# A change to a kernel

A Trainium2 kernel in Tile. Each change is traced through the code before it is run; then its result is given, and at the end why.

## The inputs

From the reference program:

~~~python
D_MODEL = 2048
BATCH = 1
SEQ = 512
DEPTH = 1
DEC_BATCH = 8
DEC_SEQ = 16
PAST_LEN = 512
CHUNK = 64
HEAD_DIM = 128
GDN_HEADS = 8
GDN_CONV = 4
SWA_HEADS = 8
SWA_KV_HEADS = 2
SWA_GROUP = SWA_HEADS // SWA_KV_HEADS
WINDOW = 128
D_FF = 5632
FFN_CONV = 3
N_MOD = 6
EPS = 1e-6
GDN_WIDTH = GDN_HEADS * HEAD_DIM
SWA_WIDTH = SWA_HEADS * HEAD_DIM
KV_WIDTH = SWA_KV_HEADS * HEAD_DIM
QKV_D_WIDTH = 3 * GDN_WIDTH
MIX_WIDTH = GDN_WIDTH + SWA_WIDTH
IN_WIDTH = QKV_D_WIDTH + GDN_WIDTH + 2 * GDN_HEADS + SWA_WIDTH + 2 * KV_WIDTH
kernel_name = 'hybrid_gdn_swa_convffn_stream_step'
_drawn_inputs = setup_inputs
def setup_inputs(seed: int = 0) -> dict:
    key = jax.random.key(seed)
    kit = iter(jax.random.split(key, 40))
    f32 = jnp.float32
    def nrm(shape, scale=1.0):
        return jax.random.normal(next(kit), shape, f32) * scale
    dt = jnp.exp(jax.random.uniform(next(kit), (DEPTH, GDN_HEADS), f32, math.log(1e-3), math.log(1e-1)))
    return {
        'x_prompt': nrm((BATCH, SEQ, D_MODEL)),
        'x_sample': nrm((DEC_BATCH, DEC_SEQ, D_MODEL)),
        'state_conv_qkv': nrm((DEPTH, DEC_BATCH, GDN_CONV - 1, QKV_D_WIDTH)),
        'state_delta': nrm((DEPTH, DEC_BATCH, GDN_HEADS, HEAD_DIM, HEAD_DIM), 0.1),
        'cache_swa_k': nrm((DEPTH, DEC_BATCH, WINDOW, SWA_KV_HEADS, HEAD_DIM)),
        'cache_swa_v': nrm((DEPTH, DEC_BATCH, WINDOW, SWA_KV_HEADS, HEAD_DIM)),
        'state_ffn_conv': nrm((DEPTH, DEC_BATCH, FFN_CONV - 1, 2 * D_FF)),
        'c_prompt': nrm((BATCH, D_MODEL)),
        'c_sample': nrm((DEC_BATCH, D_MODEL)),
        'ada_w': nrm((DEPTH, D_MODEL, N_MOD * D_MODEL), 0.5 * D_MODEL ** -0.5),
        'ada_b': nrm((DEPTH, N_MOD * D_MODEL), 0.1),
        'norm1_w': 1.0 + nrm((DEPTH, D_MODEL), 0.05),
        'norm2_w': 1.0 + nrm((DEPTH, D_MODEL), 0.05),
        'w_in': nrm((DEPTH, D_MODEL, IN_WIDTH), D_MODEL ** -0.5),
        'conv_qkv_w': nrm((DEPTH, GDN_CONV, QKV_D_WIDTH), GDN_CONV ** -0.5),
        'a_log': jnp.log(jax.random.uniform(next(kit), (DEPTH, GDN_HEADS), f32, 1.0, 16.0)),
        'dt_bias': dt + jnp.log(-jnp.expm1(-dt)),
        'gdn_norm_w': 1.0 + nrm((DEPTH, HEAD_DIM), 0.05),
        'q_norm_w': 1.0 + nrm((DEPTH, HEAD_DIM), 0.05),
        'k_norm_w': 1.0 + nrm((DEPTH, HEAD_DIM), 0.05),
        'sinks': nrm((DEPTH, SWA_HEADS), 0.5),
        'w_o': nrm((DEPTH, MIX_WIDTH, D_MODEL), MIX_WIDTH ** -0.5),
        'w_up': nrm((DEPTH, D_MODEL, 2 * D_FF), D_MODEL ** -0.5),
        'ffn_conv_w': nrm((DEPTH, FFN_CONV, 2 * D_FF), FFN_CONV ** -0.5),
        'ffn_conv_b': nrm((DEPTH, 2 * D_FF), 0.02),
        'w_down': nrm((DEPTH, D_FF, D_MODEL), D_FF ** -0.5),
    }
def setup_inputs(seed=0):
    import zlib
    import numpy as np
    out = dict(_drawn_inputs(seed))
    spreads = {}
    factors = {'gdn_norm_w': 7.27, 'q_norm_w': 28.155, 'sinks': 64.0, 'ffn_conv_b': 8.0}
    for name, (base, spread) in spreads.items():
        noise = np.random.default_rng([zlib.crc32(name.encode()), seed]).standard_normal(out[name].shape)
        drawn = base * np.exp(spread * noise) if base else spread * noise
        out[name] = __import__('jax').numpy.asarray(drawn.astype(out[name].dtype))
    for name, factor in factors.items():
        out[name] = (out[name] * factor).astype(out[name].dtype)
    return out
~~~

## The kernel

This version passes the check below. Parts that the changes do not touch are left out, as marked.

~~~python
import numpy as np
import concourse.bass as bass
import concourse.tile as tile
from concourse import mybir
F32 = mybir.dt.float32
F32R = mybir.dt.float32r
I32 = mybir.dt.int32
AF = mybir.ActivationFunctionType
ALU = mybir.AluOpType
AX = mybir.AxisListType
PSUM = bass.MemoryType.PSUM
P = 128
DM = 2048
KC = 16
NT = 640
HALF = 320
NB = 8
TS = 16
# ... lines 19 to 23 left out
MAGIC = 1597463007.0
C_ID, C_UP, C_UD, C_BD, C_AB = 0, 128, 256, 384, 512
C_MP, C_MD, C_LV, C_BM = 0, 128, 256, 256 + 128 * NLEV
C_END = C_BM + 8
# ... lines 28 to 33 stand in the diff
    def __init__(self, tc, d, o):
        self.tc, self.nc, self.d, self.o = tc, tc.nc, d, o
    def rsqrt(self, pool, v, y, shape, tag, eng=None):
        e = self.nc.vector
# ... lines 38 to 42 left out
        for _ in range(3):
# ... lines 44 to 46 left out
    def run(self):
        tc = self.tc
        with tc.tile_pool(name="cst", bufs=1) as cp, \
             tc.tile_pool(name="act", bufs=1) as ap, \
             tc.tile_pool(name="wgt", bufs=3) as wp, \
             tc.tile_pool(name="psm", bufs=2, space=PSUM) as pm:
            self.cp, self.ap, self.wp, self.pm = cp, ap, wp, pm
            self.consts()
            with tc.tile_pool(name="psx", bufs=4, space=PSUM) as px:
                self.px = px
# ... lines 57 to 59 left out
    def consts(self):
        nc, cp, d = self.nc, self.cp, self.d
        self.ident = cp.tile([P, P], F32, name="ident")
        nc.gpsimd.dma_start(out=self.ident, in_=d["cab"][:, C_ID:C_ID + P])
        self.ones = cp.tile([P, P], F32, name="ones")
        nc.gpsimd.memset(self.ones, 1.0)
        self.cS = cp.tile([P, KC, 32], F32, name="cS")
        self.adab = cp.tile([P, 96], F32, name="adab")
        nc.gpsimd.dma_start(out=self.adab, in_=d["adab"])
        self.nw = cp.tile([P, 2, KC], F32, name="nw")
        nc.gpsimd.dma_start(out=self.nw, in_=d["nw"])
        self.mod = cp.tile([P, 24, 4, 9], F32, name="mod")
        self.A = [cp.tile([P, KC, 9], F32, name=f"A{i}") for i in range(2)]
    def new_acts(self, nm):
        out = []
        for k in range(KC):
            hi = self.ap.tile([P, NT], F32R, tag=f"ah{k}", name=f"{nm}h{k}")
            lo = self.ap.tile([P, NT], F32R, tag=f"al{k}", name=f"{nm}l{k}")
            out.append((hi, lo))
        return out
    def split_act(self, src, hi, lo):
        nc = self.nc
        nc.scalar.copy(out=hi, in_=src)
        nc.vector.tensor_tensor(out=lo, in0=src, in1=hi.bitcast(F32), op=ALU.subtract)
    def raw(self, src, w=1024):
        t = self.wp.tile([P, 1024], F32, tag="raw", name="raw", bufs=self.RAWB)
        self.nc.sync.dma_start(out=t[:, 0:w], in_=src)
        return t
    RAWB = 3
    UB = 3
    def unit(self, raw, half):
        nc = self.nc
        hi = self.wp.tile([P, 4, P], F32R, tag="hi", name="whi", bufs=self.UB)
        lo = self.wp.tile([P, 4, P], F32R, tag="lo", name="wlo", bufs=self.UB)
        src = raw[:, half * 512:(half + 1) * 512].rearrange("p (k m) -> p k m", k=4)
        nc.scalar.copy(out=hi, in_=src)
        nc.vector.tensor_tensor(out=lo, in0=src, in1=hi.bitcast(F32), op=ALU.subtract)
        return hi, lo
    def mm_unit(self, ps, hi, lo, acts, first, last):
        nc = self.nc
        n = len(acts)
        for k in range(n):
            xh, xl = acts[k]
            seq = ((hi, xh), (hi, xl), (lo, xh))
            for i, (w, x) in enumerate(seq):
                for s in range(2):
# ... lines 106 to 111 stand in the diff
    def block(self, src, acts):
        ps, pv = self.main_ps()
        for r in range(2):
            raw = self.raw(src[:, r])
            for h in range(2):
# ... lines 117 to 137 stand in the diff
        m = self.mod[:, cg]
        nc.vector.tensor_reduce(out=m, in_=pt[:, :, :, 0:9].rearrange("p c j b -> p c b j"), axis=AX.X,
                                op=ALU.add)
        nc.vector.tensor_tensor(out=m, in0=m,
                                in1=self.adab[:, 4 * cg:4 * cg + 4].unsqueeze(2).to_broadcast([P, 4, 9]),
                                op=ALU.add)
        part, g = divmod(cg, 4)
        if part in (1, 4):
            i = 0 if part == 1 else 1
            a = self.A[i][:, 4 * g:4 * g + 4, :]
            nc.vector.tensor_scalar(out=a, in0=m, scalar1=1.0, scalar2=None, op0=ALU.add)
            nc.vector.tensor_tensor(out=a, in0=a,
                                    in1=self.nw[:, i, 4 * g:4 * g + 4].unsqueeze(2).to_broadcast([P, 4, 9]),
                                    op=ALU.mult)
    def modv(self, part, kc):
        return self.mod[:, 4 * part + kc // 4, kc % 4, :]
    def row_rstd(self, pool, acc, rB):
        nc, px = self.nc, self.px if self.px else None
        pq = self.misc_ps()
# ... lines 157 to 167 left out
        p1 = self.misc_ps()
        p2 = self.misc_ps()
# ... lines 170 to 172 left out
        nc.scalar.copy(out=rB[:, 0:512], in_=p1)
        nc.scalar.copy(out=rB[:, 512:640], in_=p2[:, 0:P])
    def misc_ps(self):
        if self.px:
            return self.px.tile([P, 512], F32, tag="ps", name="misc")
        return self.pm2.tile([P, 2, 512], F32, tag="mm2", name="misc2")[:, 0]
    def modulate(self, pool, x, rB, i, kc, hi, lo):
        nc = self.nc
        A, sh = self.A[i][:, kc], self.modv(3 * i, kc)
        t = pool.tile([P, NT], F32, tag="hx", name="hx", bufs=2)
        nc.vector.tensor_tensor(out=t, in0=x, in1=rB, op=ALU.mult)
        h = pool.tile([P, NT], F32, tag="hh", name="hh", bufs=2)
# ... lines 185 to 187 left out
        def bc(v):
            return v[:, 1:9].rearrange("p (s b) -> p s b", s=2).unsqueeze(3).to_broadcast([P, 2, 4, TS])
        nc.gpsimd.tensor_tensor(out=hd, in0=td, in1=bc(A), op=ALU.mult)
        nc.gpsimd.tensor_tensor(out=hd, in0=hd, in1=bc(sh), op=ALU.add)
# ... lines 192 to 199 stand in the diff
            xs = []
            acc = p0.tile([P, NT], F32, name="ss_acc")
            for k in range(KC):
                x = p0.tile([P, NT], F32, tag=f"x{k}", name=f"x{k}")
                nc.sync.dma_start(out=x, in_=d["xT"][:, k])
                xs.append(x)
# ... lines 206 to 222 stand in the diff
        rv = raw[:, 0:256].rearrange("p (k m) -> p k m", k=KC)
        st = pool.tile([P, KC, 48], F32R, name="ab_st")
        nc.gpsimd.memset(st.bitcast(F32), 0.0)
        nc.scalar.copy(out=st[:, :, 0:16], in_=rv)
        nc.vector.tensor_tensor(out=st[:, :, 32:48], in0=rv, in1=st[:, :, 0:16].bitcast(F32), op=ALU.subtract)
        ps, pv = self.main_ps()
        for k in range(KC):
            for i in range(2):
                for s in range(2):
                    nc.tensor.matmul(out=pv[s][0:48], lhsT=st[:, k, :],
                                     rhs=self.h[k][i][:, s * HALF:(s + 1) * HALF],
                                     start=k == 0 and i == 0, stop=k == KC - 1 and i == 1)
        a48 = pool.tile([48, NT], F32, name="a48")
        pp, pd = ps_halves(ps)
        nc.scalar.copy(out=a48[:, 0:512].rearrange("p (s c) -> p s c", s=2), in_=pp[0:48])
        nc.scalar.copy(out=a48[:, 512:640].rearrange("p (s b t) -> p s b t", s=2, t=TS), in_=pd[0:48])
        pt = px.tile([P, 512], F32, tag="ps", name="ab_pt")
        for t in range(5):
            nc.tensor.matmul(out=pt[:, 16 * t:16 * t + 16], lhsT=a48[:, t * P:(t + 1) * P],
                             rhs=self.sel[0:48, :], start=True, stop=True)
        abt = pool.tile([P, 5, 16], F32, name="abt")
        nc.vector.tensor_copy(out=abt, in_=pt[:, 0:80].rearrange("p (t c) -> p t c", c=16))
        def tl(nm):
# ... lines 246 to 266 left out
        nc.scalar.activation(out=nx, in_=nx, func=AF.Exp)
        v.tensor_scalar(out=nx, in0=nx, scalar1=1.0, scalar2=None, op0=ALU.add)
        v.reciprocal(out=b, in_=nx)
        gm = pool.tile([P, 8, 8], F32, name="gm")
        v.tensor_tensor(out=gm, in0=self.bm.unsqueeze(2).to_broadcast([P, 8, 8]),
                        in1=g[:, 4, :].unsqueeze(1).to_broadcast([P, 8, 8]), op=ALU.mult)
        cab = pool.tile([P, C_AB], F32, name="cab")
        nc.gpsimd.dma_start(out=cab, in_=d["cab"])
        pg = px.tile([P, 512], F32, tag="ps", name="ab_pg")
        gp = g[:, 0:4, :].rearrange("p t h -> p (t h)")
        for (lo, n, w, r) in ((0, 32, cab[:, C_UP:C_UP + P], gp), (32, 8, cab[:, C_UD:C_UD + P], g[:, 4, :]),
                              (40, 32, self.ones, gp), (72, 8, cab[:, C_BD:C_BD + P], g[:, 4, :]),
                              (80, 64, self.ones, gm.rearrange("p b h -> p (b h)"))):
            nc.tensor.matmul(out=pg[:, lo:lo + n], lhsT=w, rhs=r, start=True, stop=True)
# ... lines 281 to 293 left out
        pr = px.tile([P, 512], F32, tag="ps", name="ab_pr")
# ... lines 295 to 300 left out
    def conv_block(self, ps, blk, dst):
# ... lines 302 to 305 left out
        pp, pd = ps_halves(ps)
        nc.gpsimd.memset(ext[:, 0:3], 0.0)
        st = self.xp.tile([P, 8, 3], F32, tag="cst", name="cst", bufs=2)
        nc.gpsimd.dma_start(out=st, in_=self.d["cst"][blk])
        nc.gpsimd.tensor_copy(out=ed[:, :, 0:3], in_=st)
        nc.scalar.copy(out=ext[:, 3:515].rearrange("p (s c) -> p s c", s=2), in_=pp)
        nc.scalar.copy(out=ed[:, :, 3:19].rearrange("p (s b) t -> p s b t", s=2), in_=pd)
# ... lines 313 to 326 left out
        nc, gp, v, g = self.nc, self.gp, self.nc.vector, self.nc.gpsimd
# ... lines 328 to 354 left out
    def expand(self, xc):
        nc, gp = self.nc, self.gp
        bmb = self.bm.unsqueeze(1).unsqueeze(3).to_broadcast([P, 5, 8, TS])
        out = []
        for a in range(2):
# ... lines 360 to 362 left out
            out.append(o)
        return out
    def inverse(self, LT, nbr, X, XT, nt=4):
        nc, px, gp = self.nc, self.px, self.gp
        def ps():
            return px.tile([P, 512], F32, tag="ps", name="inv_ps")[:, 0:nt * P].rearrange("p (t c) -> p t c", c=P)
# ... lines 369 to 388 left out
    def gdn_a(self, h, kq, vT):
        nc, px, gp, v = self.nc, self.px, self.gp, self.nc.vector
        def bank(nm):
            return px.tile([P, 512], F32, tag="ps", name=nm)
# ... lines 393 to 404 left out
        nc.gpsimd.tensor_copy(out=kqd[:, :, 0, :], in_=kq[:, 4, 0, :].rearrange("p (b t) -> p b t", t=TS))
        nc.gpsimd.tensor_tensor(out=kqd[:, :, 1, :], in0=kq[:, 4, 1, :].rearrange("p (b t) -> p b t", t=TS),
# ... lines 407 to 413 left out
        def sqsum(ps, out, n):
            sq = gp.tile([P, NT], F32, tag="t25", name="sq", bufs=1)
            nc.scalar.activation(out=sq[:, 0:n * P], in_=ps[:, 0:n * P], func=AF.Square)
            v.tensor_reduce(out=out, in_=sq[:, 0:n * P].rearrange("p (t c) -> p t c", c=P), axis=AX.X, op=ALU.add)
        pq = bank("pq")
        tr(lambda t: kq[:, t, 1, :], 4, pq)
        sqsum(pq, ss[:, 1, 0:4], 4)
        pk = bank("pk")
        tr(lambda t: kq[:, t, 0, :], 4, pk)
        sqsum(pk, ss[:, 0, 0:4], 4)
        pd = bank("pd")
        tr(lambda t: (kq[:, 4, 0, :], kq[:, 4, 1, :], vT[:, 512:640])[t], 3, pd)
        sqsum(pd, ss[:, :, 4], 2)
# ... lines 427 to 436 left out
        tr(lambda t: vT[:, t * P:(t + 1) * P], 4, pv)
# ... lines 438 to 442 left out
        v.tensor_scalar(out=kd[:, 4], in0=pd[:, 0:P], scalar1=sc[:, 0, 4:5], scalar2=None, op0=ALU.mult)
        v.tensor_scalar(out=vb[:, 4], in0=pd[:, 256:384], scalar1=self.beta[:, 4, h:h + 1], scalar2=None,
                        op0=ALU.mult)
        LQ = gp.tile([P, 2, 5, P], F32, tag="LQ", name="LQ", bufs=2)
        for t0, n in ((0, 2), (2, 2), (4, 1)):
            pl = bank("pl")
            for t in range(t0, t0 + n):
                nc.tensor.matmul(out=pl[:, (t - t0) * 256:(t - t0 + 1) * 256], lhsT=kq[:, t, 0, :],
                                 rhs=kq[:, t].rearrange("p a c -> p (a c)"), start=True, stop=True)
# ... lines 452 to 458 left out
        return kq, LQ, xc, kd, vb, qg, kqd, sc, r
    def gdn_b(self, h, kq, LQ, xc, kd, vb, qg, kqd, sc, r):
        nc, px, gp, v = self.nc, self.px, self.gp, self.nc.vector
        nbr, nbgr = sc[:, 1], sc[:, 2]
        def bank(nm):
            return px.tile([P, 512], F32, tag="ps", name=nm)
# ... lines 465 to 467 left out
        def sqsum(ps, out, n):
            sq = gp.tile([P, 512], F32, tag="sqb", name="sqb", bufs=1)
            nc.scalar.activation(out=sq[:, 0:n * P], in_=ps[:, 0:n * P], func=AF.Square)
            v.tensor_reduce(out=out, in_=sq[:, 0:n * P].rearrange("p (t c) -> p t c", c=P), axis=AX.X, op=ALU.add)
# ... lines 472 to 474 left out
        oT = gp.tile([P, NT], F32, tag="oT", name="oT", bufs=1)
        gw = self.hw[:, 0:1]
        def finish(po, n, tl, tag):
# ... lines 478 to 488 left out
            on = gp.tile([P, 4, P], F32, tag="sqb", name="on", bufs=1)[:, 0:n]
            v.tensor_tensor(out=on, in0=po[:, 0:w].rearrange("p (t c) -> p t c", c=P),
                            in1=y.unsqueeze(2).to_broadcast([P, n, P]), op=ALU.mult)
            pt = bank("pt")
            tr(lambda t: on[:, t], n, pt)
            return pt
# ... lines 495 to 509 left out
        nc.scalar.copy(out=vn, in_=pvn[:, 0:P])
        pod = bank("pod")
        nc.tensor.matmul(out=pod[:, 0:P], lhsT=kqs[:, 1].rearrange("p b t -> p (b t)"), rhs=self.ident,
                         start=True, stop=False)
        nc.tensor.matmul(out=pod[:, 0:P], lhsT=LQ[:, 1, 4, :], rhs=vn, start=False, stop=True)
        v.tensor_tensor(out=S0, in0=S0, in1=self.eglb[:, :, h].unsqueeze(2).to_broadcast([P, 8, P]), op=ALU.mult)
        for q in range(2):
            vm = gp.tile([P, 4, P], F32, tag="vm", name="vm", bufs=1)
            nc.gpsimd.tensor_tensor(out=vm, in0=vn.unsqueeze(1).to_broadcast([P, 4, P]),
                                    in1=self.bm[:, 4 * q:4 * q + 4].unsqueeze(2).to_broadcast([P, 4, P]),
                                    op=ALU.mult)
            pu = bank("pu")
            nc.tensor.matmul(out=pu, lhsT=kd[:, 4], rhs=vm.rearrange("p b c -> p (b c)"), start=True, stop=True)
            v.tensor_tensor(out=S0[:, 4 * q:4 * q + 4], in0=S0[:, 4 * q:4 * q + 4],
                            in1=pu.rearrange("p (b c) -> p b c", c=P), op=ALU.add)
        nc.sync.dma_start(out=self.o["sdel"][h], in_=S0)
        pt = finish(pod, 1, 4, "d")
        nc.scalar.activation(out=halves(oT)[1], in_=pt[:, 0:P].rearrange("p (s b t) -> p s b t", s=2, t=TS),
# ... lines 528 to 530 left out
        for t in range(4):
            if S is None:
                rt = vb[:, 0]
            else:
                p1 = bank("p1")
                nc.tensor.matmul(out=p1[:, 0:P], lhsT=kq[:, t, 0, :], rhs=S, start=True, stop=True)
# ... lines 537 to 542 left out
            nc.scalar.copy(out=vt, in_=p2[:, 0:P])
# ... lines 544 to 546 left out
            if S is None:
# ... lines 548 to 552 left out
            nc.tensor.matmul(out=po[:, t * P:(t + 1) * P], lhsT=LQ[:, 1, t, :], rhs=vt, start=S is None, stop=True)
            S = Sn
        nc.sync.dma_start(out=self.o["pdel"][h], in_=S)
        pt = finish(po, 4, 0, "")
        nc.scalar.activation(out=halves(oT)[0], in_=pt.rearrange("p (s c) -> p s c", s=2), func=AF.Copy, scale=gw)
# ... lines 558 to 567 stand in the diff
        sq = sp.tile([P, 5, P], F32, tag="t2", name="ksq", bufs=1)
        pb = [px.tile([P, 512], F32, tag="ps", name="kps") for _ in range(2)]
        def pv(t):
            return pb[t // 4][:, (t % 4) * P:(t % 4 + 1) * P]
        for t in range(5):
            nc.tensor.transpose(out=pv(t), in_=kr[:, t], identity=self.ident)
        nc.scalar.activation(out=sq[:, 0:4], in_=pb[0].rearrange("p (t c) -> p t c", c=P), func=AF.Square)
        nc.scalar.activation(out=sq[:, 4], in_=pb[1][:, 0:P], func=AF.Square)
        v.tensor_reduce(out=ss, in_=sq, axis=AX.X, op=ALU.add)
        v.tensor_scalar(out=ss, in0=ss, scalar1=1.0 / P, scalar2=EPS, op0=ALU.mult, op1=ALU.add)
        self.rsqrt(sp, ss, y, [P, 5], "kr")
        for t in range(5):
            v.tensor_scalar(out=kn[:, t], in0=pv(t), scalar1=y[:, t:t + 1], scalar2=None, op0=ALU.mult)
        pc = [px.tile([P, 512], F32, tag="ps", name="kpt") for _ in range(2)]
        for t in range(5):
            nc.tensor.transpose(out=pc[t // 4][:, (t % 4) * P:(t % 4 + 1) * P], in_=kn[:, t], identity=self.ident)
        kT = sp.tile([P, NT], F32, tag="kT", name="kT", bufs=1)
        nc.scalar.activation(out=kT[:, 0:512], in_=pc[0], func=AF.Copy, scale=self.hw[:, 2:3])
        nc.scalar.activation(out=kT[:, 512:640], in_=pc[1][:, 0:P], func=AF.Copy, scale=self.hw[:, 2:3])
        nc.gpsimd.dma_start(out=self.o["pk"][:, kv], in_=kT[:, 384:512])
        nc.gpsimd.dma_start(out=self.o["sk"][:, kv, :, 112:128],
                            in_=kT[:, 512:640].rearrange("p (b t) -> p b t", t=TS))
        kw = sp.tile([P, NT], F32, tag="kw", name="kw", bufs=2)
        nc.gpsimd.tensor_scalar(out=kw, in0=kT, scalar1=self.hw[:, 1:2], scalar2=None, op0=ALU.mult)
# ... lines 592 to 601 stand in the diff
            for m in range(4):
                c = (4 * g + m) * 64
                w = P if c < 448 else 64
                nc.tensor.transpose(out=pb[0:w, m * P:(m + 1) * P], in_=vT[:, c:c + w], identity=self.ident)
            if g == 0:
                nc.scalar.copy(out=V[:, 0:4], in_=pb.rearrange("p (m c) -> p m c", c=P))
            else:
                nc.scalar.copy(out=V[:, 4:7], in_=pb[:, 0:384].rearrange("p (m c) -> p m c", c=P))
                nc.scalar.copy(out=V[0:64, 7], in_=pb[0:64, 384:512])
        Vn = sp.tile([P, P], F32, tag="Vn", name="Vn", bufs=2)
        nc.gpsimd.tensor_copy(out=Vn, in_=vT[:, 512:640])
        nc.gpsimd.dma_start(out=self.o["pv"][:, kv, :], in_=V[:, 6])
        return V, Vn
    def swa_rq(self, sp, q):
        nc, px, v = self.nc, self.px, self.nc.vector
        ss = sp.tile([P, 8], F32, tag="qss", name="qss", bufs=1)
        y = sp.tile([P, 8], F32, tag="qy", name="qy", bufs=2)
        for g in range(2):
            pb = px.tile([P, 512], F32, tag="ps", name="qps")
            for m in range(4):
                nc.tensor.transpose(out=pb[:, m * P:(m + 1) * P], in_=q[:, 4 * g + m], identity=self.ident)
            sq = sp.tile([P, 512], F32, tag="t2", name="qsq", bufs=1)
            nc.scalar.activation(out=sq, in_=pb, func=AF.Square)
            v.tensor_reduce(out=ss[:, 4 * g:4 * g + 4], in_=sq.rearrange("p (t c) -> p t c", c=P), axis=AX.X,
# ... lines 626 to 643 left out
    def swa_pair(self, sp, p, q, kw, V):
        nc, px, v = self.nc, self.px, self.nc.vector
        kv = p // 2
# ... lines 647 to 650 left out
        for c2 in range(4):
            pb = px.tile([P, 512], F32, tag="ps", name="sps")
            for c in (2 * c2, 2 * c2 + 1):
                lo = max(0, 128 - 64 * c)
                o = (c % 2) * 192
                nc.tensor.matmul(out=pb[:, o + lo:o + 192], lhsT=q[:, c],
                                 rhs=kw[kv][:, (c - 2) * 64 + lo:c * 64 + 64], start=True, stop=True)
                v.scalar_tensor_tensor(out=s[:, c, lo:192], in0=pb[:, o + lo:o + 192], scalar=rq[:, c:c + 1],
                                       in1=self.alip[:, p, lo:192], op0=ALU.mult, op1=ALU.add)
        self.softmax(sp, s, self.snk[:, p:p + 1])
        stg = [sp.tile([P, 512], F32, tag=f"t{i}", name=f"stg{i}", bufs=1) for i in range(2)]
        for g in range(2):
            pa = px.tile([P, 4, P], F32, tag="ps", name="pta")
            pb = px.tile([P, 4, P], F32, tag="ps", name="ptb")
            A = sp.tile([P, 4, P], F32, tag="t3", name="pA", bufs=1)
            B = sp.tile([64, 4, P], F32, tag="pB", name="pB", bufs=1)
            for m in range(4):
                c = 4 * g + m
                if c >= 2:
                    nc.tensor.transpose(out=pa[:, m], in_=s[:, c, 0:128], identity=self.ident)
                elif c == 1:
                    nc.tensor.transpose(out=pa[0:64, m], in_=s[:, c, 64:128], identity=self.ident)
                nc.tensor.transpose(out=pb[0:64, m], in_=s[:, c, 128:192], identity=self.ident)
            if g == 0:
                nc.scalar.copy(out=A[:, 2:4], in_=pa[:, 2:4])
                nc.scalar.copy(out=A[0:64, 1], in_=pa[0:64, 1])
            else:
                nc.scalar.copy(out=A, in_=pa)
            v.tensor_copy(out=B, in_=pb[0:64])
            po = px.tile([P, 4, 2, 64], F32, tag="ps", name="pos")
            for m in range(4):
                c = 4 * g + m
                out = po[:, m].rearrange("p a t -> p (a t)")
                if c >= 2:
                    nc.tensor.matmul(out=out, lhsT=V[kv][:, c - 2, :], rhs=A[:, m], start=True, stop=False)
                elif c == 1:
                    nc.tensor.matmul(out=out, lhsT=V[kv][0:64, 0, :], rhs=A[0:64, m], start=True, stop=False)
                nc.tensor.matmul(out=out, lhsT=V[kv][0:64, c, :], rhs=B[:, m], start=c == 0, stop=True)
            for i in range(2):
                nc.scalar.copy(out=stg[i][:, 256 * g:256 * g + 256].rearrange("p (c t) -> p c t", t=64),
# ... lines 691 to 694 left out
    def swa_dec(self, sp, qd, kw, Vn):
        nc, px, v, d = self.nc, self.px, self.nc.vector, self.d
        rq = self.swa_rq(sp, qd.rearrange("p b h t -> p b (h t)"))
        s = sp.tile([P, 8, 192], F32, tag="s", name="sd", bufs=1)
        for b in range(8):
            kc = sp.tile([P, 2, P], F32, tag="kc", name="kc", bufs=2)
            nc.gpsimd.dma_start(out=kc, in_=d["kcT"][:, :, b, :])
            nc.gpsimd.tensor_scalar(out=kc, in0=kc, scalar1=self.hw[:, 1:2], scalar2=None, op0=ALU.mult)
            pb = px.tile([P, 512], F32, tag="ps", name="sdp")
            for kv in range(2):
                lhs = qd[:, b, 4 * kv:4 * kv + 4, :].rearrange("p h t -> p (h t)")
                nc.tensor.matmul(out=pb[64 * kv:64 * kv + 64, 0:128], lhsT=lhs, rhs=kc[:, kv], start=True, stop=True)
                nc.tensor.matmul(out=pb[64 * kv:64 * kv + 64, 128:144], lhsT=lhs,
                                 rhs=kw[kv][:, 512 + b * TS:512 + b * TS + TS], start=True, stop=True)
# ... lines 709 to 711 left out
        st = sp.tile([P, 8, P], F32, tag="qp", name="std", bufs=2)
        for g in range(2):
            pa = px.tile([P, 4, P], F32, tag="ps", name="dta")
            pb = px.tile([P, 4, P], F32, tag="ps", name="dtb")
            A = sp.tile([P, 4, P], F32, tag="t3", name="dA", bufs=1)
            B = sp.tile([64, 4, P], F32, tag="pB", name="dB", bufs=1)
            for m in range(4):
                nc.tensor.transpose(out=pa[:, m], in_=s[:, 4 * g + m, 0:128], identity=self.ident)
                nc.tensor.transpose(out=pb[0:TS, m], in_=s[:, 4 * g + m, 128:144], identity=self.ident)
            nc.scalar.copy(out=A, in_=pa)
            v.tensor_copy(out=B[0:TS], in_=pb[0:TS])
            Vb = sp.tile([TS, 4, 2, P], F32, tag="Vb", name="Vb", bufs=1)
            for m2 in range(2):
                pn = px.tile([P, 2, 2, P], F32, tag="ps", name="dpn")
                for m in range(2):
                    c = (4 * g + 2 * m2 + m) * TS
                    for kv in range(2):
                        nc.tensor.transpose(out=pn[0:TS, m, kv], in_=Vn[kv][:, c:c + TS], identity=self.ident)
                v.tensor_copy(out=Vb[:, 2 * m2:2 * m2 + 2], in_=pn[0:TS])
            nc.gpsimd.dma_start(out=self.o["sv"][4 * g:4 * g + 4, 112:128].rearrange("b t k d -> t b k d"), in_=Vb)
            po = px.tile([P, 4, P], F32, tag="ps", name="dpo")
            for m in range(4):
# ... lines 734 to 736 left out
                for kv in range(2):
                    out = po[:, m, 64 * kv:64 * kv + 64]
                    nc.tensor.matmul(out=out, lhsT=vc[:, kv], rhs=A[:, m, 64 * kv:64 * kv + 64],
                                     start=True, stop=False)
                    nc.tensor.matmul(out=out, lhsT=Vb[:, m, kv, :], rhs=B[0:TS, m, 64 * kv:64 * kv + 64],
                                     start=False, stop=True)
            nc.scalar.copy(out=st[:, :, 64 * g:64 * g + 64].rearrange("p h (b t) -> p h b t", t=TS),
                           in_=po.rearrange("p b (h t) -> p h b t", t=TS))
        for hf in range(2):
            nc.gpsimd.dma_start(out=self.om[:, :, hf * HALF + 256:hf * HALF + 320].rearrange("h p c -> p h c"),
                                in_=st[:, :, 64 * hf:64 * hf + 64])
    def phase1(self):
        nc, tc, d, cp = self.nc, self.tc, self.d, self.cp
# ... lines 750 to 764 stand in the diff
            self.snk = c1.tile([P, 5], F32, name="snk")
            nc.gpsimd.dma_start(out=self.snk, in_=d["snk"])
            self.hw = c1.tile([P, 3], F32, name="hw")
            nc.gpsimd.dma_start(out=self.hw, in_=d["hw"])
            self.adt = c1.tile([P, 16], F32, name="adt")
            nc.gpsimd.dma_start(out=self.adt, in_=d["adt"])
            self.sel = c1.tile([48, 16], F32, name="sel")
            nc.gpsimd.dma_start(out=self.sel, in_=d["sel"])
            self.convw = c1.tile([P, 24, 4], F32, name="convw")
            nc.gpsimd.dma_start(out=self.convw, in_=d["convw"])
            for nm in ("beta", "gc", "ngc", "egl", "ekd", "nbg"):
                setattr(self, nm, c1.tile([P, 5, 8], F32, name=nm))
            self.eglb = c1.tile([P, 8, 8], F32, name="eglb")
            nc.gpsimd.dma_start(out=self.o["sk"][:, :, :, 0:112], in_=d["kcT"][:, :, :, 16:128])
# ... lines 779 to 796 stand in the diff
                    for i in range(2):
                        ps = self.block(d["win"][4 + 2 * p + i], self.h)
                        pp, pd = ps_halves(ps)
# ... lines 800 to 807 stand in the diff
                self.xp, self.gp = xp, gp
                for h in range(8):
                    kq = kp.tile([P, 5, 2, P], F32, tag="kq", name="kq", bufs=3)
                    vT = kp.tile([P, NT], F32, tag="vT", name="vT", bufs=1)
                    for i in range(3):
                        ps = self.block(d["win"][12 + 3 * h + i], self.h)
                        if i < 2:
                            s = 1 - i
                            dst = (kq[:, 0:4, s, :], kq[:, 4, s, :].rearrange("p (b t) -> p b t", t=TS))
                        else:
# ... lines 818 to 829 stand in the diff
                        self.gdn_b(7, *st)
                    z = xp.tile([P, NT], F32, tag="ext", name="z", bufs=2)
                    ol = xp.tile([P, NT], F32, tag="ctm", name="ol", bufs=2)
                    nc.sync.dma_start(out=ol, in_=self.od[h])
                    nc.scalar.activation(out=z.rearrange("p (s c) -> p s c", s=2), in_=ps[:, :, 0:HALF], func=AF.Silu)
                    nc.vector.tensor_tensor(out=z, in0=z, in1=ol, op=ALU.mult)
                    nc.sync.dma_start(out=self.od[h], in_=z)
    def phase2(self):
        nc, tc, d = self.nc, self.tc, self.d
        v = nc.vector
        self.px = None
        with tc.tile_pool(name="xres", bufs=1, reuse_waits="tile") as xr, \
             tc.tile_pool(name="psm2", bufs=2, space=PSUM) as pm2:
            self.pm2 = pm2
            xs = []
            for k in range(KC):
# ... lines 846 to 852 stand in the diff
                    nc.sync.dma_start(out=t, in_=self.od[k] if k < 8 else self.om[k - 8])
                    self.split_act(t, *mix[k])
                acc = pa.tile([P, NT], F32, name="acc2")
                for f in range(KC):
                    ps = self.block(d["wo"][f], mix)
                    self.resid(pa, xs[f], ps, 2, f)
                    if f == 0:
                        nc.scalar.activation(out=acc, in_=xs[f], func=AF.Square)
                    else:
# ... lines 862 to 867 stand in the diff
                for k in range(KC):
                    self.modulate(pa, xs[k], rB, 1, k, *self.h[k])
            with tc.tile_pool(name="ffn", bufs=1, reuse_waits="tile") as fp:
                self.ffn(fp, xs)
            for f in range(KC):
                nc.sync.dma_start(out=self.o["yT"][:, f], in_=xs[f])
    def resid(self, pool, x, ps, part, f):
        nc, v = self.nc, self.nc.vector
        gm = self.modv(part, f)
        pp, pd = ps_halves(ps)
        xp, xd = halves(x)
        v.scalar_tensor_tensor(out=xp, in0=pp, scalar=gm[:, 0:1], in1=xp, op0=ALU.mult, op1=ALU.add)
        t = pool.tile([P, 2, 4, TS], F32, tag="rst", name="rst", bufs=2)
        v.tensor_tensor(out=t, in0=pd, in1=gm[:, 1:9].rearrange("p (s b) -> p s b", s=2).unsqueeze(3)
                        .to_broadcast([P, 2, 4, TS]), op=ALU.mult)
        nc.gpsimd.tensor_tensor(out=xd, in0=xd, in1=t, op=ALU.add)
    def ffn(self, fp, xs):
# ... lines 885 to 889 left out
        def up(i):
            ub = []
            for j in range(2):
                blk = 2 * i + j
                ps = self.block(d["wup"][blk], self.h)
                ext = fp.tile([P, 658], F32, tag="fext", name="fext", bufs=2)
                tmp = fp.tile([P, 658], F32, tag="ftm", name="ftm", bufs=2)
                st = fp.tile([P, 18], F32, tag="fst", name="fst", bufs=4)
                ed = ext[:, 514:658].rearrange("p (b t) -> p b t", t=18)
                pp, pd = ps_halves(ps)
                nc.gpsimd.memset(ext[:, 0:2], 0.0)
                nc.gpsimd.dma_start(out=st[:, 0:16], in_=d["fst"][blk])
                nc.gpsimd.tensor_copy(out=ed[:, :, 0:2], in_=st[:, 0:16].rearrange("p (b t) -> p b t", t=2))
                nc.scalar.copy(out=ext[:, 2:514].rearrange("p (s c) -> p s c", s=2), in_=pp)
                nc.scalar.copy(out=ed[:, :, 2:18].rearrange("p (s b) t -> p s b t", s=2), in_=pd)
# ... lines 905 to 915 left out
                ub.append(tmp)
            m = fp.tile([P, NT], F32, tag="fm", name="fm", bufs=1)
# ... lines 918 to 924 left out
            hi = fp.tile([P, NT], F32R, tag="mh", name="mh", bufs=6)
            lo = fp.tile([P, NT], F32R, tag="ml", name="ml", bufs=6)
            self.split_act(m, hi, lo)
            acts[i] = (hi, lo)
        def down(g):
            a = [acts.pop(G * g + k) for k in range(G)]
            for f2 in range(8):
                raw = self.raw(d["wdn"][g, f2])
                for q in range(2):
                    f = 2 * f2 + q
                    ps, pv = self.main_ps2(f)
                    hi, lo = self.unit(raw, q)
                    self.mm_unit(pv, hi, lo, a, True, True)
# ... lines 938 to 945 left out
    def main_ps2(self, f):
# ... lines 947 to 949 left out
            ps = self.pm.tile([P, 2, 512], F32, tag="mm", name="mmd")
        return ps, [ps[:, s, 0:HALF] for s in range(2)]
# ... lines 952 to 961 left out
def consts_np():
    f = np.float32
    cm = np.zeros((P, C_END), f)
    ca = np.zeros((P, C_AB), f)
    i, j = np.arange(P)[:, None], np.arange(P)[None, :]
    same = i // TS == j // TS
# ... lines 968 to 1054 left out
~~~

## The check

Each version is built for the chip and then run in the instruction-level simulator with its race detector on. The run must end, and the outputs must be finite and agree with the reference within bounds. A version can fail by a data race, a semaphore race, a deadlock, NaN or inf, wrong values, a read of memory that it has not written, or a refusal by the build. The simulator fills memory that was never written with NaN and refuses most reads of bytes that still belong to an earlier tile. Tile gives a tile its slot at its first write; tiles of one tag take their slots in the order in which the code first writes them, while other ready work may be reordered; a deadlock over slots is found when the kernel is built.

## Change 1, to the kernel above

~~~diff
--- before.py
+++ after.py
@@ -28,6 +28,14 @@
 def halves(t):
     v = t.rearrange("p (s c) -> p s c", s=2)
     return v[:, :, 0:256], v[:, :, 256:320].rearrange("p s (b t) -> p s b t", t=TS)
+def ps_evac(nc, ps, outp, outd):
+    if isinstance(ps, list):
+        for s in range(2):
+            nc.scalar.copy(out=outp[:, s], in_=ps[s][:, 0:256])
+            nc.scalar.copy(out=outd[:, s], in_=ps[s][:, 256:320].rearrange("p (b t) -> p b t", t=TS))
+    else:
+        nc.scalar.copy(out=outp, in_=ps[:, :, 0:256])
+        nc.scalar.copy(out=outd, in_=ps[:, :, 256:320].rearrange("p s (b t) -> p s b t", t=TS))
 def ps_halves(ps):
     return ps[:, :, 0:256], ps[:, :, 256:320].rearrange("p s (b t) -> p s b t", t=TS)
 class Kern:
@@ -106,6 +114,18 @@
                     nc.tensor.matmul(out=ps[s], lhsT=w[:, k, :], rhs=x[:, s * HALF:(s + 1) * HALF],
                                      start=first and k == 0 and i == 0,
                                      stop=last and k == n - 1 and i == 2)
+    def ada_run(self, cgs):
+        for cg in cgs:
+            yield from self.ada(cg)
+    def fill(self, n):
+        self.credit += n
+        while self.credit >= 1:
+            self.credit -= 1
+            if self.filler is not None and next(self.filler, self) is self:
+                self.filler = None
+    credit = 0.0
+    filler = None
+    rate = 0.0
     def main_ps(self):
         ps = self.pm.tile([P, 2, 512], F32, tag="mm", name="mm")
         return ps, [ps[:, s, 0:HALF] for s in range(2)]
@@ -117,21 +137,26 @@
                 u = 2 * r + h
                 hi, lo = self.unit(raw, h)
                 self.mm_unit(pv, hi, lo, acts[4 * u:4 * u + 4], u == 0, u == 3)
+                self.fill(self.rate)
         return ps
     def ada(self, cg):
-        nc, d, px = self.nc, self.d, self.px
-        ps = px.tile([P, 512], F32, tag="ps", name="ada_ps")
-        for r in range(8):
-            raw = self.raw(d["adaw"][cg, r])
-            for q in range(2):
-                kc = 2 * r + q
-                j = kc % 4
+        nc, d = self.nc, self.d
+        ps = self.misc_ps()
+        for q4 in range(4):
+            raw = []
+            for r in range(2):
+                t = self.arp.tile([P, 1024], F32, tag="araw", name="araw")
+                nc.sync.dma_start(out=t, in_=d["adaw"][cg, 2 * q4 + r])
+                raw.append(t)
+            for j in range(4):
+                kc = 4 * q4 + j
                 nc.tensor.matmul(out=ps[32 * j:32 * j + 32, :], lhsT=self.cS[:, kc, :],
-                                 rhs=raw[:, q * 512:(q + 1) * 512], start=kc < 4, stop=kc >= 12,
+                                 rhs=raw[j // 2][:, (j % 2) * 512:(j % 2 + 1) * 512], start=kc < 4, stop=kc >= 12,
                                  tile_position=(0, 32 * j))
-        sb = self.wp.tile([P, 1024], F32, tag="raw", name="ada_sb", bufs=self.RAWB)[:, 0:512]
+            yield
+        sb = self.arp.tile([P, 512], F32, tag="asb", name="ada_sb", bufs=1)
         nc.scalar.copy(out=sb, in_=ps)
-        pt = px.tile([P, 4, 4, 32], F32, tag="ps", name="ada_pt")
+        pt = self.misc_ps().rearrange("p (a j c) -> p a j c", a=4, j=4)
         for c in range(4):
             nc.tensor.transpose(out=pt[:, c].rearrange("p j c -> p (j c)"), in_=sb[:, c * P:(c + 1) * P],
                                 identity=self.ident)
@@ -192,8 +217,8 @@
         self.split_act(h, hi, lo)
     def phase0(self):
         nc, tc, d = self.nc, self.tc, self.d
-        with tc.tile_pool(name="p0", bufs=1) as p0:
-            self.ep = p0
+        with tc.tile_pool(name="p0", bufs=1) as p0, tc.tile_pool(name="ar0", bufs=6) as arp:
+            self.arp = arp
             cT = p0.tile([P, KC, 32], F32, name="cT")
             nc.sync.dma_start(out=cT, in_=d["cT"])
             nc.scalar.activation(out=self.cS, in_=cT, func=AF.Silu)
@@ -206,17 +231,29 @@
                 if k == 0:
                     nc.scalar.activation(out=acc, in_=x, func=AF.Square)
                 else:
-                    sq = p0.tile([P, NT], F32, tag="sq", name="sq", bufs=2)
+                    sq = p0.tile([P, NT], F32, tag="sq", name="sq", bufs=1)
                     nc.scalar.activation(out=sq, in_=x, func=AF.Square)
                     nc.vector.tensor_tensor(out=acc, in0=acc, in1=sq, op=ALU.add)
             rB = p0.tile([P, NT], F32, name="rB")
             self.row_rstd(p0, acc, rB)
             self.h = self.new_acts("h")
+            early = []
+            for i in range(3):
+                if i < 2:
+                    early.append(self.main_ps()[1])
+                else:
+                    early.append([self.misc_ps()[:, 0:HALF] for _ in range(2)])
             for g in range(4):
-                self.ada(g)
-                self.ada(4 + g)
+                for _ in self.ada_run((g, 4 + g)):
+                    pass
                 for k in range(4 * g, 4 * g + 4):
                     self.modulate(p0, xs[k], rB, 0, k, *self.h[k])
+                for i in range(3):
+                    raw = self.wp.tile([P, 1024], F32, tag="raw", name="raw", bufs=self.RAWB)
+                    nc.sync.dma_start(out=raw[:, 0:512], in_=d["win"][i, :, g // 2, (g % 2) * 512:(g % 2 + 1) * 512])
+                    hi, lo = self.unit(raw, 0)
+                    self.mm_unit(early[i], hi, lo, self.h[4 * g:4 * g + 4], g == 0, g == 3)
+            self.early = early
     def ab(self, pool):
         nc, d, px = self.nc, self.d, self.px
         raw = self.raw(d["wab"], 256)
@@ -558,10 +595,9 @@
         nc.sync.dma_start(out=self.od[h], in_=oT)
     def swa_norm_k(self, sp, kv, ps):
         nc, px, v = self.nc, self.px, self.nc.vector
-        pp, pd = ps_halves(ps)
         kr = sp.tile([P, 5, P], F32, tag="t0", name="kr", bufs=1)
-        nc.scalar.copy(out=kr[:, 0:4].rearrange("p (s t) c -> p s (t c)", s=2), in_=pp)
-        nc.scalar.copy(out=kr[:, 4].rearrange("p (s b t) -> p s b t", s=2, t=TS), in_=pd)
+        ps_evac(nc, ps, kr[:, 0:4].rearrange("p (s t) c -> p s (t c)", s=2),
+                kr[:, 4].rearrange("p (s b t) -> p s b t", s=2, t=TS))
         ss = sp.tile([P, 5], F32, tag="kss", name="kss", bufs=1)
         y = sp.tile([P, 5], F32, tag="ky", name="ky", bufs=1)
         kn = sp.tile([P, 5, P], F32, tag="t1", name="kn", bufs=1)
@@ -592,10 +628,9 @@
         return kw
     def swa_v(self, sp, kv, ps):
         nc, px = self.nc, self.px
-        pp, pd = ps_halves(ps)
         vT = sp.tile([P, NT], F32, tag="t3", name="svT", bufs=1)
-        nc.scalar.copy(out=vT[:, 0:512].rearrange("p (s c) -> p s c", s=2), in_=pp)
-        nc.scalar.copy(out=vT[:, 512:640].rearrange("p (s b t) -> p s b t", s=2, t=TS), in_=pd)
+        ps_evac(nc, ps, vT[:, 0:512].rearrange("p (s c) -> p s c", s=2),
+                vT[:, 512:640].rearrange("p (s b t) -> p s b t", s=2, t=TS))
         V = sp.tile([P, 8, P], F32, tag="V2", name="V2", bufs=2)
         for g in range(2):
             pb = px.tile([P, 512], F32, tag="ps", name="vps")
@@ -750,15 +785,7 @@
         self.gcd = tc.dram_tile([40, P], F32, name="gcd")
         self.od = tc.dram_tile([8, P, NT], F32, name="od")
         self.om = tc.dram_tile([8, P, NT], F32, name="om")
-        ada_left = list(range(8, 24))
-        ada_left = [8, 9, 10, 11, 12, 13, 14, 15, 16, 17, 18, 19, 20, 21, 22, 23]
-        cnt = [0]
-        def filler():
-            cnt[0] += 1
-            if cnt[0] % 2 == 0 and ada_left:
-                self.ada(ada_left.pop(0))
         with tc.tile_pool(name="c1", bufs=1) as c1, tc.tile_pool(name="kqp", bufs=1) as kp:
-            self.ep = c1
             self.cmat = c1.tile([P, C_END], F32, name="cmat")
             nc.gpsimd.dma_start(out=self.cmat, in_=d["cmat"])
             self.bm = self.cmat[:, C_BM:C_BM + 8]
@@ -779,18 +806,20 @@
             nc.gpsimd.dma_start(out=self.o["sv"][:, 0:112], in_=d["cv"][:, 16:128])
             with tc.tile_pool(name="abp", bufs=1, reuse_waits="tile") as abp:
                 self.ab(abp)
-            with tc.tile_pool(name="swa", bufs=1, reuse_waits="tile") as sp:
+            with tc.tile_pool(name="swa", bufs=1, reuse_waits="tile") as sp, \
+                 tc.tile_pool(name="ar1", bufs=3, reuse_waits="tile") as arp:
                 self.alip = sp.tile([P, 4, 192], F32, name="alip")
                 nc.gpsimd.dma_start(out=self.alip, in_=d["alip"])
                 self.alid = sp.tile([P, 144], F32, name="alid")
                 nc.gpsimd.dma_start(out=self.alid, in_=d["alid"])
                 kw, V = [], []
+                self.arp = arp
+                self.filler = self.ada_run(range(8, 16))
+                self.rate = 32 / 36.0
                 for kv in range(2):
-                    kw.append(self.swa_norm_k(sp, kv, self.block(d["win"][kv], self.h)))
-                    filler()
-                for kv in range(2):
-                    V.append(self.swa_v(sp, kv, self.block(d["win"][2 + kv], self.h)))
-                    filler()
+                    kw.append(self.swa_norm_k(sp, kv, self.early[kv]))
+                V.append(self.swa_v(sp, 0, self.early[2]))
+                V.append(self.swa_v(sp, 1, self.block(d["win"][3], self.h)))
                 qd = sp.tile([P, 8, 8, TS], F32, name="qd")
                 for p in range(4):
                     q = sp.tile([P, 8, 2, 64], F32, tag="qp", name="qp", bufs=2)
@@ -800,8 +829,8 @@
                         nc.scalar.copy(out=q[:, :, i, :].rearrange("p (s c) t -> p s c t", s=2),
                                        in_=pp.rearrange("p s (c t) -> p s c t", t=64))
                         nc.scalar.copy(out=qd[:, :, 2 * p + i, :].rearrange("p (s b) t -> p s b t", s=2), in_=pd)
-                        filler()
                     self.swa_pair(sp, p, q.rearrange("p c a t -> p c (a t)"), kw, [x[0] for x in V])
+                self.fill(1e3)
                 self.swa_dec(sp, qd, kw, [x[1] for x in V])
             with tc.tile_pool(name="gdx", bufs=1, reuse_waits="tile") as xp, \
                  tc.tile_pool(name="gdn", bufs=1, reuse_waits="tile") as gp:
@@ -818,12 +847,9 @@
                             dst = (vT[:, 0:512].rearrange("p (t c) -> p t c", t=4),
                                    vT[:, 512:640].rearrange("p (b t) -> p b t", t=TS))
                         self.conv_block(ps, 8 * i + h, dst)
-                        filler()
                     if h:
                         self.gdn_b(h - 1, *st)
                     st = self.gdn_a(h, kq, vT)
-                while ada_left:
-                    self.ada(ada_left.pop(0))
                 for h in range(8):
                     ps = self.block(d["win"][36 + h], self.h)
                     if h == 0:
@@ -846,7 +872,11 @@
                 x = xr.tile([P, NT], F32, tag=f"x{k}", name=f"xr{k}")
                 nc.gpsimd.dma_start(out=x, in_=d["xT"][:, k])
                 xs.append(x)
-            with tc.tile_pool(name="p2a", bufs=1, reuse_waits="tile") as pa:
+            with tc.tile_pool(name="p2a", bufs=1, reuse_waits="tile") as pa, \
+                 tc.tile_pool(name="ar2", bufs=4, reuse_waits="tile") as arp:
+                self.arp = arp
+                self.filler = self.ada_run(range(16, 24))
+                self.rate = 32 / 56.0
                 mix = self.new_acts("m")
                 for k in range(KC):
                     t = pa.tile([P, NT], F32, tag="mx", name="mx", bufs=4)
@@ -862,6 +892,7 @@
                         sq = pa.tile([P, NT], F32, tag="sq2", name="sq2", bufs=2)
                         nc.scalar.activation(out=sq, in_=xs[f], func=AF.Square)
                         v.tensor_tensor(out=acc, in0=acc, in1=sq, op=ALU.add)
+                self.fill(1e3)
                 rB = pa.tile([P, NT], F32, name="rB2")
                 self.row_rstd(pa, acc, rB)
                 self.h = self.new_acts("g")
~~~

### Trace

1. The diff, hunk by hunk.
 - `ps_evac`: ScalarE copies out of PSUM, from a list of two half views or from one tile.
 - `ada_run`, `fill`, `credit`, `filler`, `rate`: a generator driver.
 - `block`: calls `self.fill(self.rate)` after each unit.
 - `ada`: becomes a generator; weights go to tag `araw`, staging to `asb`, and PSUM comes from `misc_ps`.
 - `phase0`: pool `ar0` with 6 bufs; `sq` drops to 1 buf; three `early` accumulators, two of tag `mm` and one made of two `ps` tiles, are left open for phase 1.
 - `swa_norm_k` and `swa_v`: evacuate through `ps_evac`.
 - `phase1`: the old filler is removed; pool `ar1`; K and V0 use `early`; `fill(1e3)` precedes `swa_dec`.
 - GDN loop: filler calls removed.
 - `phase2`: pool `ar2`, groups 16 to 23, and `fill(1e3)` before `row_rstd`.

2. Does `fill` end, and does it run every group? `next(self.filler, self) is self` is true only at exhaustion. Each `ada` yields 4 times, so eight groups give 32 yields and then exhaustion. `fill(1e3)` makes about 1000 passes, and once `filler` is None they only count down. No call re-enters the generator, because `ada` calls neither `block` nor `fill`. This closes.

3. Are the modulation values written before they are read? Part 2 is groups 8 to 11, all run by the `fill(1e3)` in phase 1, before `resid(..., 2, f)`. Parts 3 and 4 are groups 12 to 19. Groups 16 to 19 are traced before `modulate(pa, xs[k], rB, 1, ...)` because the second `fill(1e3)` stands ahead of it. Part 5, groups 20 to 23, is also complete there. In phase 0, pass `g` runs `(g, 4 + g)` before modulating k=4g..4g+3. All reads follow their writers.

4. Are the `ada` indices right? For q4=0, raws r=0,1 serve j=0..3, so kc=0..3 uses raw `j // 2`, half `j % 2`. That equals the old r=kc//2, q=kc%2. For q4=3, kc=12..15 comes from r=6,7. `start=kc < 4` opens each 32-partition quadrant once. The Trainium skill's PSUM page states that clearing goes by bank and quadrant, so the four interleaved groups do not clear one another. The new `pt` is [P,512] viewed as a=4, j=4, c=32, which is 512 columns. Closed.

5. Is the early weight slice right? `block` takes `src[:, r]` and half h, with u=2r+h. The new code takes r=g//2 and columns (g%2)*512, then acts 4g..4g+3. At g=0 it is r=0, columns 0; at g=3 it is r=1, columns 512. `unit(raw, 0)` reads columns 0:512, which the DMA wrote. The start flag is at g==0 and the stop flag at g==3. The values agree.

6. SBUF in phase 0, in bytes. `cst`: 512+512+2048+384+128+3456+1152 = 8192. `act`: 32×2560 = 81920. `wgt`: raw 12288, hi and lo 12288. `p0`: cT 2048, x 40960, acc, sq and rB 7680, hx and hh 10240, `rs_d` 2560, plus small `rsqrt` tiles. `ar0`: 24576+2048. The sum is about 204900 of about 212,800, leaving about 7.7 KiB.

7. PSUM slots of `ps`, with bufs=4. During phase 0 the third accumulator holds two, leaving two for the `ps` and `pt` of `ada`. In the SWA phase an unfinished `ada` holds one, and `swa_pair` holds `pa`, `pb` and `po`, making four. Does `ab` fit with two held? Its `pt`, `pg` and `pr` come one after another, so two free slots appear enough, subject to omitted lines.

8. PSUM slots of `mm`, with bufs=2 in `psm`. `early.append(self.main_ps()[1])` runs for i=0 and i=1. Both are first written at g=0 and last written at g=3. Both slots stay held until their readers run: `kw.append(self.swa_norm_k(sp, kv, self.early[kv]))`. Who asks for `mm` in between? `self.ab(abp)` stands before the swa pool and contains `ps, pv = self.main_ps()`, then matmuls into `pv[s][0:48]`. That is a third live `mm` tile with two slots.

9. Could the scheduler save this by running the evacuation first? The order of first writes within `mm` is early0, early1, ab's tile. The matmul of `ab` therefore waits for a release of early0 or early1: that of early0 needs both `ps_evac` pairs of `swa_norm_k(0)`, and that of early1 comes behind it, since `kr` has bufs=1. Those copies write `kr`, a tile of pool `swa`. That pool is opened after `abp` closes, in the space that `abp` gave back, and `reuse_waits="tile"` makes a tile there wait for the `abp` tiles whose bytes it covers.

10. Does `kr` cover such bytes? In code order `abp` starts with `ab_st` at 0..3072, then `a48` at 3072..5632, then `abt` and the small tiles, with `cab` (2048) among them. `swa` starts with `alip` (4×192×4 = 3072) and `alid` (576), so `kr` would be 3648..6208. That lies over `a48`, which is written only from ab's `mm` tile: `nc.scalar.copy(out=a48[:, 0:512]..., in_=pp[0:48])`. So `kr` waits for `a48`, `a48` waits for ab's matmuls, these wait for an `mm` slot, and the slot waits for the copy into `kr`. The exact offsets depend on the allocator. But `abp` holds several more tiles downstream of the same matmul, so another offset inside that region gives the same cycle.

11. Correction on strength: if `kr` lay wholly beyond `abp`, the evacuation could be scheduled early and the slot freed. Code-order layout puts it inside.

12. Remaining places. In `phase2`, `misc_ps` takes `pm2` tiles; an open `ada` holds one and its `pt` takes the other. `block` uses `psm`, a separate pool, and the generator is exhausted before `row_rstd`. `asb` with one buf is written and read within one group. No fault shows there.

13. Weighing: values, indices and initialisation hold. The one serious fault is the pair of open `mm` accumulators across `ab`, which takes a third `mm` tile before their readers. Slot cycles are found at build, so this would be met before any run. The forecast is a deadlock, with residual doubt over pool layout.

Verdict before the run: it deadlocks (chance of passing: 10 in 100).

### Result

The version deadlocked.

~~~text
DeadlockException: Deadlock detected!
Tile araw_1484 (needed by I-1485, InstDMACopy from kernel.py::149) is waiting for a slot of tag 'araw' (without tag= or offset=, a tile's tag is its name) of pool 'ar1' (bufs=3); all of that tag's slots are held by araw_1444, araw_1446, araw_1482.
Tile mm_1119 (needed by I-1120, InstMatmult from kernel.py::269) is waiting for a slot of tag 'mm' (without tag= or offset=, a tile's tag is its name) of pool 'psm' (bufs=2); all of that tag's slots are held by mm_240, mm_241.
Tile whi_1490 (needed by I-1492, InstTensorCopy from kernel.py::103) is waiting for a slot of tag 'hi' of pool 'wgt' (bufs=3); all of that tag's slots are held by whi_1387, whi_1415, whi_1454.
Tile raw_1710 (needed by I-1711, InstDMACopy from kernel.py::94) is waiting for a slot of tag 'raw' (without tag= or offset=, a tile's tag is its name) of pool 'wgt' (bufs=3); all of that tag's slots are held by raw_1452, raw_1549, raw_1633.
If the tiles on a line above must be live at the same time, raise bufs= for their tag or give some of them another tag.
  line 1082, in kernel: with tile.TileContext(nc) as tc:
~~~

## Trying a fix

Steps 8 to 10 found it: mm_1119 is the accumulator of `ab`, refused because mm_240 and mm_241 are the two open `early` tiles. The araw, whi and raw lines are likely work queued behind. The repair must give `ab` accumulators outside tag `mm`; two `ps` slots are free.

~~~diff
--- before.py
+++ after.py
@@ -263,5 +263,5 @@
         nc.scalar.copy(out=st[:, :, 0:16], in_=rv)
         nc.vector.tensor_tensor(out=st[:, :, 32:48], in0=rv, in1=st[:, :, 0:16].bitcast(F32), op=ALU.subtract)
-        ps, pv = self.main_ps()
+        pv = [self.misc_ps()[:, 0:HALF] for _ in range(2)]
         for k in range(KC):
             for i in range(2):
@@ -271,7 +271,6 @@
                                      start=k == 0 and i == 0, stop=k == KC - 1 and i == 1)
         a48 = pool.tile([48, NT], F32, name="a48")
-        pp, pd = ps_halves(ps)
-        nc.scalar.copy(out=a48[:, 0:512].rearrange("p (s c) -> p s c", s=2), in_=pp[0:48])
-        nc.scalar.copy(out=a48[:, 512:640].rearrange("p (s b t) -> p s b t", s=2, t=TS), in_=pd[0:48])
+        ps_evac(nc, [x[0:48] for x in pv], a48[:, 0:512].rearrange("p (s c) -> p s c", s=2),
+                a48[:, 512:640].rearrange("p (s b t) -> p s b t", s=2, t=TS))
         pt = px.tile([P, 512], F32, tag="ps", name="ab_pt")
         for t in range(5):
~~~

`ab` no longer asks for `mm`, so the `abp` tiles under `kr` finish and the early evacuations can run. Its two accumulators fill the `ps` slots beside the third early accumulator: 2 + 2 = 4. Copies into `a48` free them before `ab_pt`. `kps` and `kpt` also pass through two slots. The remaining risk is a left-out line of `ab` needing three `ps` tiles, or a later fault that the deadlock hid; a pass is likelier than not. Chance of passing: 76 in 100.

The patched version passed the check.

The pass confirms that taking `ab` off tag `mm` breaks the cycle, and that two `ps` slots carry it beside the third early accumulator, left-out lines included, though not on a chip. The patch cures the fault and keeps all of the change. It gives up slack: while both halves of `ab` are open, all four `ps` slots are taken. The repair did not have to leave tag `mm`, as the try says it must: by the same reasoning, calling `ab` behind the early readers would free the `mm` slots before it asks, if its tiles had room there.

## Why change 1 failed

Tiles of one tag are first written in code order, as the check's text says, so a tile gets no slot while all are held by tiles whose last readers wait, directly or through space, on that same tile. Before the change the K blocks were computed behind `ab`, so neither of their `mm` tiles was open when `ab` asked for its own. That the first evacuation waits for space of `abp` is likely but not shown, since the message names no such tile.

On a chip. The build stops while the instructions are being ordered, so no program exists and nothing reaches a chip.

The trace in hindsight. The forecast was right. Step 8 decided it, and the message prints its wait for a third `mm` tile. Steps 9 to 11 supply the other half of the cycle. They rest on a guessed layout ("`kr` would be 3648..6208"), and the message names neither `kr` nor `abp`. That both early tiles are still held shows that not even the first evacuation was finished, which fits step 10 and bears on the doubt in step 11. The patched version leaves the pools as they were, so its pass does not prove that layout. Step 7's `ps` count for `ab` leaned on left-out lines; the pass bears it out, with both halves of `ab` added to that tag.

To carry over. When a change keeps tiles, here accumulators, live across a later stage, count the tiles of their tag that the stages before their last readers request. If the slots do not suffice, check whether those readers wait for those same stages, be it through data, through slots or, as is likely here, through pool space.
